# Full 128-row PE transposes for the 64-token sample tile: attention probabilities and softmax reciprocals

A Trainium2 kernel in raw Bass, reviewed for correctness before it was run.

## The reference

~~~python
import jax, jax.numpy as jnp
from jax import lax
import numpy as np
D_MODEL = 1024
BATCH = 1
SEQ = 512
DEPTH = 1
DEC_BATCH = 1
DEC_SEQ = 64
PAST_LEN = 256
CHUNK = 64
Q_BLOCK = 128
N_MEM = 256
FOX_HEADS = 8
FOX_HEAD_DIM = 64
FOX_WIDTH = FOX_HEADS * FOX_HEAD_DIM
MLA_HEADS = 8
MLA_NOPE_DIM = 64
MLA_ROPE_DIM = 32
MLA_V_DIM = 64
MLA_WIDTH = MLA_HEADS * MLA_V_DIM
MLA_Q_RANK = 384
MLA_KV_RANK = 256
MIX_WIDTH = FOX_WIDTH + MLA_WIDTH
MEM_HEADS = 4
MEM_HEAD_DIM = 128
MEM_WIDTH = MEM_HEADS * MEM_HEAD_DIM
D_FF = -(-8 * D_MODEL // (3 * 256)) * 256
ROPE_THETA = 10000.0
RMS_EPS = 1e-6
FORGET_BIAS_INIT = 3.0
FOX_SCALE = FOX_HEAD_DIM ** -0.5
MLA_SCALE = (MLA_NOPE_DIM + MLA_ROPE_DIM) ** -0.5
MEM_SCALE = MEM_HEAD_DIM ** -0.5
IN_SPLITS = (FOX_WIDTH, FOX_WIDTH, FOX_WIDTH, FOX_HEADS, MLA_Q_RANK, MLA_KV_RANK, MLA_ROPE_DIM)
IN_WIDTH = 3 * FOX_WIDTH + FOX_HEADS + MLA_Q_RANK + MLA_KV_RANK + MLA_ROPE_DIM
kernel_name = "hybrid_fox_mla_streaming_step"
def rms_norm(x, g):
    xf = x.astype(jnp.float32)
    y = xf * lax.rsqrt(jnp.mean(xf * xf, axis=-1, keepdims=True) + RMS_EPS)
    return (y * g.astype(jnp.float32)).astype(x.dtype)
def rope_tables(pos):
    half = MLA_ROPE_DIM // 2
    inv = ROPE_THETA ** (-jnp.arange(half, dtype=jnp.float32) / half)
    ang = pos.astype(jnp.float32)[:, None] * inv[None, :]
    return jnp.cos(ang), jnp.sin(ang)
def apply_rope(x, cos, sin):
    xf = x.astype(jnp.float32)
    x1, x2 = jnp.split(xf, 2, axis=-1)
    return jnp.concatenate([x1 * cos - x2 * sin, x2 * cos + x1 * sin], axis=-1).astype(x.dtype)
def attend(q, k, v, q_pos, k_pos, scale, unit, q_bias=None, k_bias=None):
    s = jnp.einsum("bqhd,bkhd->bhqk", q, k).astype(jnp.float32) * scale
    if q_bias is not None:
        s = s + jnp.swapaxes(q_bias, 1, 2)[..., :, None] - jnp.swapaxes(k_bias, 1, 2)[..., None, :]
    visible = (k_pos[None, :] // unit) <= (q_pos[:, None] // unit)
    s = jnp.where(visible, s, -jnp.inf)
    p = jax.nn.softmax(s, axis=-1).astype(v.dtype)
    return jnp.einsum("bhqk,bkhd->bqhd", p, v)
def attend_blocks(q, k, v, q_pos, k_pos, scale, unit, q_bias=None, k_bias=None):
    B, T, H, dk = q.shape
    nb = T // Q_BLOCK
    qb = jnp.swapaxes(q.reshape(B, nb, Q_BLOCK, H, dk), 0, 1)
    pb = q_pos.reshape(nb, Q_BLOCK)
    if q_bias is None:
        out = lax.map(lambda a: attend(a[0], k, v, a[1], k_pos, scale, unit), (qb, pb))
    else:
        bb = jnp.swapaxes(q_bias.reshape(B, nb, Q_BLOCK, H), 0, 1)
        out = lax.map(lambda a: attend(a[0], k, v, a[1], k_pos, scale, unit, a[2], k_bias), (qb, pb, bb))
    return jnp.swapaxes(out, 0, 1).reshape(B, T, H, v.shape[-1])
def project_mixers(h, pos, w_in, b_f, g_cq, w_uq, g_ckv):
    B, T, _ = h.shape
    z = h @ w_in
    offs = np.cumsum(IN_SPLITS)[:-1].tolist()
    q_f, k_f, v_f, f_logit, c_q, c_kv, k_r = jnp.split(z, offs, axis=-1)
    fox_q = q_f.reshape(B, T, FOX_HEADS, FOX_HEAD_DIM)
    fox_k = k_f.reshape(B, T, FOX_HEADS, FOX_HEAD_DIM)
    fox_v = v_f.reshape(B, T, FOX_HEADS, FOX_HEAD_DIM)
    logf = jax.nn.log_sigmoid((f_logit + b_f).astype(jnp.float32))
    cos, sin = rope_tables(pos)
    q_m = (rms_norm(c_q, g_cq) @ w_uq).reshape(B, T, MLA_HEADS, MLA_NOPE_DIM + MLA_ROPE_DIM)
    q_nope, q_rope = jnp.split(q_m, [MLA_NOPE_DIM], axis=-1)
    mla_q = jnp.concatenate([q_nope, apply_rope(q_rope, cos[:, None, :], sin[:, None, :])], axis=-1)
    ckv = rms_norm(c_kv, g_ckv)
    kr = apply_rope(k_r, cos, sin)
    return fox_q, fox_k, fox_v, logf, mla_q, ckv, kr
def mla_keys_values(ckv, kr, w_ukv):
    B, S, _ = ckv.shape
    kv = (ckv @ w_ukv).reshape(B, S, MLA_HEADS, MLA_NOPE_DIM + MLA_V_DIM)
    k_nope, v = jnp.split(kv, [MLA_NOPE_DIM], axis=-1)
    k = jnp.concatenate([k_nope, jnp.broadcast_to(kr[:, :, None, :], (B, S, MLA_HEADS, MLA_ROPE_DIM))], axis=-1)
    return k, v
def memory_kv(mem, g_mem_src, w_mk, w_mv):
    B, M, _ = mem.shape
    m = rms_norm(mem, g_mem_src)
    return ((m @ w_mk).reshape(B, M, MEM_HEADS, MEM_HEAD_DIM),
            (m @ w_mv).reshape(B, M, MEM_HEADS, MEM_HEAD_DIM))
def trunk_layer(x, pos, mem_k, mem_v, past, w):
    (g_mix, w_in, b_f, g_cq, w_uq, g_ckv, w_ukv, g_fox_out, g_mla_out, w_o,
     g_mem, w_mq, w_mo, g_ffn, w_gate, w_up, w_down) = w
    B, T, _ = x.shape
    h = rms_norm(x, g_mix)
    fox_q, fox_k, fox_v, logf, mla_q, ckv, kr = project_mixers(h, pos, w_in, b_f, g_cq, w_uq, g_ckv)
    if past is None:
        cum = jnp.cumsum(logf, axis=1)
        fox_o = attend_blocks(fox_q, fox_k, fox_v, pos, pos, FOX_SCALE, 1, cum, cum)
        mk, mv = mla_keys_values(ckv, kr, w_ukv)
        mla_o = attend_blocks(mla_q, mk, mv, pos, pos, MLA_SCALE, CHUNK)
    else:
        c_fk, c_fv, c_lf, c_ckv, c_kr = past
        P = c_fk.shape[1]
        k_pos = jnp.arange(P + T, dtype=jnp.int32)
        cum = jnp.cumsum(jnp.concatenate([c_lf.astype(jnp.float32), logf], axis=1), axis=1)
        fox_o = attend(fox_q, jnp.concatenate([c_fk, fox_k], axis=1), jnp.concatenate([c_fv, fox_v], axis=1),
                       pos, k_pos, FOX_SCALE, 1, cum[:, P:], cum)
        mk, mv = mla_keys_values(jnp.concatenate([c_ckv, ckv], axis=1), jnp.concatenate([c_kr, kr], axis=1), w_ukv)
        mla_o = attend(mla_q, mk, mv, pos, k_pos, MLA_SCALE, CHUNK)
    mixed = jnp.concatenate([rms_norm(fox_o.reshape(B, T, FOX_WIDTH), g_fox_out),
                             rms_norm(mla_o.reshape(B, T, MLA_WIDTH), g_mla_out)], axis=-1)
    x = x + mixed @ w_o
    q = (rms_norm(x, g_mem) @ w_mq).reshape(B, T, MEM_HEADS, MEM_HEAD_DIM)
    s = jnp.einsum("bqhd,bmhd->bhqm", q, mem_k).astype(jnp.float32) * MEM_SCALE
    p = jax.nn.softmax(s, axis=-1).astype(mem_v.dtype)
    o = jnp.einsum("bhqm,bmhd->bqhd", p, mem_v).reshape(B, T, MEM_WIDTH)
    x = x + o @ w_mo
    hf = rms_norm(x, g_ffn)
    x = x + (jax.nn.silu(hf @ w_gate) * (hf @ w_up)) @ w_down
    return x, (fox_k, fox_v, logf, ckv, kr)
def setup_inputs(seed: int = 0) -> dict:
    key = jax.random.key(seed)
    ks = iter(jax.random.split(key, 40))
    f32 = jnp.float32
    def nrm(shape, scale=1.0):
        return jax.random.normal(next(ks), shape, f32) * scale
    def gain(n):
        return 1.0 + nrm((DEPTH, n), 0.02)
    L = DEPTH
    return {
        "x_prompt": nrm((BATCH, SEQ, D_MODEL)),
        "x_sample": nrm((DEC_BATCH, DEC_SEQ, D_MODEL)),
        "mem_prompt": nrm((BATCH, N_MEM, D_MODEL)),
        "cache_fox_k": nrm((L, DEC_BATCH, PAST_LEN, FOX_HEADS, FOX_HEAD_DIM)),
        "cache_fox_v": nrm((L, DEC_BATCH, PAST_LEN, FOX_HEADS, FOX_HEAD_DIM)),
        "cache_fox_logf": jax.nn.log_sigmoid(FORGET_BIAS_INIT + nrm((L, DEC_BATCH, PAST_LEN, FOX_HEADS))),
        "cache_mla_ckv": nrm((L, DEC_BATCH, PAST_LEN, MLA_KV_RANK)),
        "cache_mla_kr": nrm((L, DEC_BATCH, PAST_LEN, MLA_ROPE_DIM)),
        "cache_mem_k": nrm((L, DEC_BATCH, N_MEM, MEM_HEADS, MEM_HEAD_DIM)),
        "cache_mem_v": nrm((L, DEC_BATCH, N_MEM, MEM_HEADS, MEM_HEAD_DIM)),
        "g_mix": gain(D_MODEL),
        "w_in": nrm((L, D_MODEL, IN_WIDTH), D_MODEL ** -0.5),
        "b_f": FORGET_BIAS_INIT + nrm((L, FOX_HEADS), 0.1),
        "g_cq": gain(MLA_Q_RANK),
        "w_uq": nrm((L, MLA_Q_RANK, MLA_HEADS * (MLA_NOPE_DIM + MLA_ROPE_DIM)), MLA_Q_RANK ** -0.5),
        "g_ckv": gain(MLA_KV_RANK),
        "w_ukv": nrm((L, MLA_KV_RANK, MLA_HEADS * (MLA_NOPE_DIM + MLA_V_DIM)), MLA_KV_RANK ** -0.5),
        "g_fox_out": gain(FOX_WIDTH),
        "g_mla_out": gain(MLA_WIDTH),
        "w_o": nrm((L, MIX_WIDTH, D_MODEL), MIX_WIDTH ** -0.5),
        "g_mem_src": gain(D_MODEL),
        "w_mk": nrm((L, D_MODEL, MEM_WIDTH), D_MODEL ** -0.5),
        "w_mv": nrm((L, D_MODEL, MEM_WIDTH), D_MODEL ** -0.5),
        "g_mem": gain(D_MODEL),
        "w_mq": nrm((L, D_MODEL, MEM_WIDTH), D_MODEL ** -0.5),
        "w_mo": nrm((L, MEM_WIDTH, D_MODEL), MEM_WIDTH ** -0.5),
        "g_ffn": gain(D_MODEL),
        "w_gate": nrm((L, D_MODEL, D_FF), D_MODEL ** -0.5),
        "w_up": nrm((L, D_MODEL, D_FF), D_MODEL ** -0.5),
        "w_down": nrm((L, D_FF, D_MODEL), D_FF ** -0.5),
        "g_final": 1.0 + nrm((D_MODEL,), 0.02),
    }
def reference(x_prompt, x_sample, mem_prompt, cache_fox_k, cache_fox_v, cache_fox_logf,
              cache_mla_ckv, cache_mla_kr, cache_mem_k, cache_mem_v,
              g_mix, w_in, b_f, g_cq, w_uq, g_ckv, w_ukv, g_fox_out, g_mla_out, w_o,
              g_mem_src, w_mk, w_mv, g_mem, w_mq, w_mo, g_ffn, w_gate, w_up, w_down, g_final):
    t_p = x_prompt.shape[1]
    t_s = x_sample.shape[1]
    past_len = cache_fox_k.shape[2]
    pos_p = jnp.arange(t_p, dtype=jnp.int32)
    pos_s = past_len + jnp.arange(t_s, dtype=jnp.int32)
    xp, xs = x_prompt, x_sample
    rows_p, rows_s, mem_p = [], [], []
    for l in range(DEPTH):
        w = (g_mix[l], w_in[l], b_f[l], g_cq[l], w_uq[l], g_ckv[l], w_ukv[l], g_fox_out[l], g_mla_out[l], w_o[l],
             g_mem[l], w_mq[l], w_mo[l], g_ffn[l], w_gate[l], w_up[l], w_down[l])
        mk_p, mv_p = memory_kv(mem_prompt, g_mem_src[l], w_mk[l], w_mv[l])
        xp, rp = trunk_layer(xp, pos_p, mk_p, mv_p, None, w)
        past = (cache_fox_k[l], cache_fox_v[l], cache_fox_logf[l], cache_mla_ckv[l], cache_mla_kr[l])
        xs, rs = trunk_layer(xs, pos_s, cache_mem_k[l], cache_mem_v[l], past, w)
        rows_p.append(rp)
        rows_s.append(rs)
        mem_p.append((mk_p, mv_p))
    y_prompt = rms_norm(xp, g_final)
    y_sample = rms_norm(xs, g_final)
    p_fox_k = jnp.stack([r[0] for r in rows_p])
    p_fox_v = jnp.stack([r[1] for r in rows_p])
    p_fox_logf = jnp.stack([r[2] for r in rows_p])
    p_mla_ckv = jnp.stack([r[3] for r in rows_p])
    p_mla_kr = jnp.stack([r[4] for r in rows_p])
    p_mem_k = jnp.stack([m[0] for m in mem_p])
    p_mem_v = jnp.stack([m[1] for m in mem_p])
    s_fox_k = jnp.stack([r[0] for r in rows_s])
    s_fox_v = jnp.stack([r[1] for r in rows_s])
    s_fox_logf = jnp.stack([r[2] for r in rows_s])
    s_mla_ckv = jnp.stack([r[3] for r in rows_s])
    s_mla_kr = jnp.stack([r[4] for r in rows_s])
    return (y_prompt, y_sample, p_fox_k, p_fox_v, p_fox_logf, p_mla_ckv, p_mla_kr, p_mem_k, p_mem_v,
            s_fox_k, s_fox_v, s_fox_logf, s_mla_ckv, s_mla_kr)
_drawn_inputs = setup_inputs
def setup_inputs(seed=0):
    import zlib
    import numpy as np
    out = dict(_drawn_inputs(seed))
    spreads = {}
    factors = {'g_cq': 5.288,
     'g_ckv': 3.034,
     'g_fox_out': 5.478,
     'g_mla_out': 5.395,
     'g_mem_src': 2.948,
     'g_mem': 8.0,
     'g_ffn': 5.029,
     'g_final': 7.551,
     'cache_mla_ckv': 8.0,
     'cache_mla_kr': 4.365}
    for name, (base, spread) in spreads.items():
        noise = np.random.default_rng([zlib.crc32(name.encode()), seed]).standard_normal(out[name].shape)
        drawn = base * np.exp(spread * noise) if base else spread * noise
        out[name] = __import__('jax').numpy.asarray(drawn.astype(out[name].dtype))
    for name, factor in factors.items():
        out[name] = (out[name] * factor).astype(out[name].dtype)
    return out
~~~

## The kernel before

This version passed the check below.

Parts that the change does not touch are left out, as marked.

~~~python
from contextlib import ExitStack
import numpy as np
import concourse.bass as bass
from concourse import mybir
F32 = mybir.dt.float32
F32R = mybir.dt.float32r
BF16 = mybir.dt.bfloat16
ALU = mybir.AluOpType
ACT = mybir.ActivationFunctionType
AX = mybir.AxisListType.X
D = 1024
TP, TS = 512, 64
T = TP + TS
HT = T // 2
PAST = 256
NK = TP + PAST + TS
HK = NK // 2
H, HD = 8, 64
QR, KVR, RD = 384, 256, 32
NM, MH, MD = 256, 4, 128
FF = 2816
KT = D // 128
FT = FF // 128
TT = 5
WB = 1024
FOX_SCALE = HD ** -0.5
MLA_SCALE = (HD + RD) ** -0.5
MEM_SCALE = MD ** -0.5
EPS = 1e-6
BIG = 3.0e38
MASKED = -1.0e30
B_G, B_CQ2, B_CKV, B_V, B_QK = 0, 4, 5, 7, 11
B_UQ = (19, 21, 22, 24)
B_KV = (20, 23)
B_WOF, B_MK, B_WOM, B_MV, B_MQ = (25, 26, 28, 30), (27, 29, 31, 33), (32, 34, 36, 38), (35, 37, 39, 41), (40, 42, 43, 44)
B_MO = 45
B_FRONT = 49
BLOCK_COLS = [768 if b < 4 or b in B_UQ else 1024 for b in range(B_FRONT)]
BLOCK_AT = [sum(BLOCK_COLS[:b]) for b in range(B_FRONT + 1)]
DOWN_K = (8, 8, 6)
TICKS = 80
LAST = 96
QK_AT = (1, 3, 5, 7, 10, 12, 15, 17, 20, 22)
UQ_AT = (25, 34, 36, 46, 50, 56, 64, 70)
KP_AT = (30, 40, 54, 60)
V_AT = ((27, 32, 33, 42, 43, 44, 45), (52, 53, 58, 59, 62, 63, 66))
RB_AT = (23, 28, 38, 48, 68, 74, 78, 86)
FC_AT = 67
FR_AT = 72
WO_AT = (76, 80, 82, 84, 88, 90, 92, 94)
CHUNKS = sorted([t + k for t in UQ_AT + KP_AT + RB_AT + WO_AT + (FR_AT,) for k in (0, 1)]
# ... lines 52 to 55 left out
FILLER_END = {14: QK_AT[1], 15: QK_AT[3], 16: QK_AT[5], 17: QK_AT[7], 18: QK_AT[9], 19: UQ_AT[1] + 1, 20: V_AT[0][6], 21: UQ_AT[3] + 1, 22: UQ_AT[5] + 1, 23: V_AT[1][6],
              24: UQ_AT[7] + 1, 25: WO_AT[1] + 1, 26: WO_AT[3] + 1, 28: WO_AT[5] + 1, 30: WO_AT[7] + 1}
G_MIX, G_CQ, G_CKV, G_OUT, G_MEM, G_FFN, G_FIN, G_SRC, G_BF = 0, 8, 11, 13, 21, 29, 37, 45, 53
C_GAIN, C_ID, C_TABQ, C_TABK, C_MASK = 0, 64, 192, 192 + T, 192 + 2 * T
C_END = C_MASK + 256
S_EPS, S_RCM, S_RC2, S_T10, S_F10, S_NMAX, S_SUM, S_RI, S_COL, S_RCC, S_MCOL, S_MRC = (
    0, 1, 6, 11, 21, 31, 36, (56, 80), 66, 71, 76, 78)
S_LSD, S_LRC = S_SUM, S_SUM + 10
def tok(tt):
    return 128 if tt < 4 else TS
def build(nc, i_, o_, cum_dram):
# ... lines 67 to 98 left out
    tabk, _ = place("tabk", [128, T], F32, c)
    rb, c = place("rb", [128, TT, 2, 64], F32, c)
    krf, c2 = place("krf", [128, NK], F32, c)
    osum, _ = place("osum", [64, T], F32, c)
# ... lines 103 to 111 left out
    pt = (pt0, pt1)
    probs, c2 = place("probs", [128, 1664], F32, xbase + 14848)
    assert c2 <= xbase + 21504
    xb, _ = place("xb", [128, KT, T], F32, xbase)
# ... lines 116 to 187 left out
    with ExitStack() as ctx:
        ps = ctx.enter_context(nc.psum_tensor("ps", [128, 8, 512], F32))
        flat = ps[:, :, :].rearrange("p a b -> p (a b)")
        def sem(name):
            return ctx.enter_context(nc.semaphore(name))
# ... lines 193 to 206 left out
        f_load = [sem("f_load0"), sem("f_load1")]
        f_hi, f_lo = sem("f_hi"), sem("f_lo")
        z_load, z_hi, z_lo = sem("z_load"), sem("z_hi"), sem("z_lo")
        f_used = [sem("f_used0"), sem("f_used1"), sem("f_used2")]
# ... lines 211 to 213 left out
        s_gain, s_c1, s_cv, s_clf = sem("s_gain"), sem("s_c1"), sem("s_cv"), sem("s_clf")
        s_init, s_mask, s_zero = sem("s_init"), sem("s_mask"), sem("s_zero")
        s_hhi, s_hlo, s_sq, s_acc = sem("s_hhi"), sem("s_hlo"), sem("s_sq"), sem("s_acc")
        s_gdone, s_cqhi, s_cqlo, s_cqsq, s_cqacc = (sem("s_gdone"), sem("s_cqhi"), sem("s_cqlo"), sem("s_cqsq"),
                                                    sem("s_cqacc"))
# ... lines 219 to 256 left out
        fox_k = i_["fox_k"].rearrange("p (k n) -> p k n", k=4)
        C1 = [(ident[:, :], i_["consts"][:, C_ID:C_ID + 128]),
              (mstage[:, :, :], i_["consts"][:, C_MASK:C_END].rearrange("p (a b) -> p a b", a=2)),
              (tabk[64:128, :], i_["consts"][64:128, C_TABK:C_TABK + T]),
# ... lines 261 to 265 left out
        PAIR_QK = (3, 0, 1, 2, 3, 0, 1, 2)
        PAIR_WOM = (3, 0, 1, 3, 0, 1, 3, 0)
        PAIR_MQ = (3, 0, 2, 2)
        PAIR_MO = (2, 1, 0, 3, 2, 1, 0, 3)
        P_AT = (0, 128, 384, 768, 1280)
# ... lines 271 to 283 left out
        T_OF = {0: 2, 1: 3, 2: 1, 3: 4}
        t_hi = [th[0][:, :, :], th[1][:, :, :], th[2][:, :, :], hhi[:, 0:4, x_high]]
        t_lo = [tl[0][:, :, :], tl[1][:, :, :], tl[2][:, :, :], hlo[:, 0:4, x_high]]
        W_X = [(t[:, 0:4, x_low], l[:, 0:4, x_low]) for t, l in ((hhi, hlo),)] + [(hhi[:, 4:8, x_low], hlo[:, 4:8, x_low])] \
            + [(t_hi[n], t_lo[n]) for n in range(4)] + [(hhi[:, 4:8, x_high], hlo[:, 4:8, x_high])]
        W_T = {2: 17, 3: 18, 4: 19, 5: 20}
        NW = FT - 2
        DOWN = [(m, c) for c in range(3) for m in range(2)] + [(m, c) for m in range(2, KT) for c in range(3)]
        DOWN_W = [128 * DOWN_K[c] for m, c in DOWN]
        V_S, V_G1, V_U2, V_U3, V_L2, V_L3, V_UH, V_U4, V_L4, V_U1, V_G2, V_GR, V_L6, V_HID = 1, 5, 6, 7, 8, 9, 10, 11, 12, 13, 14, 15, 16, 17
        V_OVER = {V_G1: 1, V_U2: 2, V_U3: 3, V_UH: 4, V_U4: 5, V_U1: 6, V_G2: 7, V_GR: 8, V_HID: 9}
        V_0, V_N = 8, 17
        V_LAST = V_0 + V_N * (NW - 1)
        W_FREE = {1: V_G2, 2: V_U2, 3: V_U3, 4: V_U4, 5: V_U1}
        W_SUM = {2: 1, 3: 3, 4: 0, 6: 2}
        W_LOW = {2: V_L2, 3: V_L3, 4: V_L4, 6: V_L6}
        W_POOL = {0: 1, 1: 2, 5: 3}
        W_BANK = (0, 1, 2, 3, 4, 5, 1)
# ... lines 302 to 332 left out
        def cols(u):
            return 128 * (u + 1) if u < 4 else PAST + TS
        def blocks(u):
            return u + 1 if u < 4 else 3
        def prob(u, w):
            return probs[0:tok(u), P_AT[u]:P_AT[u] + w]
        def kept(t, u):
            if u == 4:
                return t[:, 13 * 128:13 * 128 + 192].rearrange("p (b q) -> p b q", q=TS)
            n = u + 1
            at, skip = (128, 256) if u == 3 else (128 * u, 0)
            return t[:, at:at + 384 * n].rearrange("p (b q) -> p b q", q=384)[:, :, skip:skip + 128]
        def turned(s):
            u = s % 5
            return ps[:, 2 + s % 2, 0:blocks(u) * 128].rearrange("p (b q) -> p b q", q=128)[:, :, 0:tok(u)]
        def mkept(t, u):
            if u == 4:
                return t[:, 1024:1152].rearrange("p (b q) -> p b q", q=TS)
            return t[:, 0:1024].rearrange("p (b q) -> p b q", q=512)[:, :, 128 * u:128 * u + 128]
        def mturned(s):
            return ps[:, s % 2, 0:256].rearrange("p (b q) -> p b q", q=128)[:, :, 0:tok(s % 5)]
        def out_of(j):
            return fo[:, j, :] if j < 4 else olof[:, j, :]
# ... lines 356 to 359 left out
        def keys_of(t, half):
            return t[:, HK * half:HK * half + HK]
        @block.tensor
        def _(pe):
            def product(out, l, r, start, stop):
                (lh, ll), (rh, rl) = l, r
                nc.tensor.matmul(out, lh, rh, start=start, stop=False)
                nc.tensor.matmul(out, ll, rh, start=False, stop=False)
                return nc.tensor.matmul(out, lh, rl, start=False, stop=stop)
            def wide(pair, kn, w, x, first=True, last=True, k0=0, wait_k=None):
                for k in range(kn):
# ... lines 371 to 377 left out
            def columns(bank, source, tiles=TT, at=0):
                for tt in range(tiles):
                    mm = nc.tensor.matmul(ps[:, bank, at + tt:at + tt + 1], source[:, 128 * tt:128 * tt + 128], ones[:, 0:1],
                                          start=True, stop=True)
                return mm
            def spread(out, col, tiles):
                for tt in tiles:
                    n, at = tok(tt), 128 * (tt - tiles[0])
                    mm = nc.tensor.transpose(out[:, at:at + n], col[0:n, tt:tt + 1].to_broadcast([n, 128]), ident[0:n, 0:n])
                return mm
            x1 = (hhi, hlo)
            for b in range(4):
                for kk in range(2):
# ... lines 391 to 393 left out
                    elif k == 1 or kk == 0:
                        pe.wait_ge(f_lo, b + 1)
                    pe.wait_ge(s_hlo, k + 1)
                    for m, pair in enumerate((2, 0, 1)):
                        w = [front(b, lo, 2, 384)[:, kk, 128 * m:128 * m + 128] for lo in (0, 1)]
# ... lines 399 to 404 left out
            def full(b, pair):
                pe.wait_ge(f_lo, b + 1)
                wide(pair, KT, lambda k: [front(b, lo, KT, 128)[:, k, :] for lo in (0, 1)], x1).then_inc(f_used[b % 3], 1)
            full(B_CQ2, 3)
# ... lines 409 to 427 left out
            for c in range(4):
                b = B_V + c
                pe.wait_ge(f_lo, b + 1)
                for kk in range(2):
                    k = 2 * c + kk
                    for tt in range(TT):
                        a, n = 128 * tt, tok(tt)
                        mm = product(ps[0:n, tt, :], [t[:, k, a:a + n] for t in x1],
                                     [front(b, lo, 2, 512)[:, kk, :] for lo in (0, 1)], k == 0, k == 7)
# ... lines 437 to 454 left out
                    pe.wait_ge(s_vev, (2, 4)[i - 1])
                full(B_QK + i, PAIR_QK[i])
            def scores(s):
                c, u = s // 5, s % 5
                if u == 0 and c < H:
                    pe.wait_ge(x_qlo, c + 1)
                    pe.wait_ge(x_klo, c + 1)
                    pe.wait_ge(x_qdup, c + 1)
                    pe.wait_ge(x_kdup, c + 1)
                    pe.wait_ge(s_bias[c % 2], 32 if c < 4 else 48 if c < 6 else 64)
                elif u == 0 and c >= H:
                    m = c - H
                    pe.wait_ge(s_uqlo, m + 1)
                    pe.wait_ge(s_fev, nth(KP_AT[m // 2] + 1) + 1)
                    if m < 4:
                        pe.wait_ge(s_krc, 2 * m + 2)
                if s < 2:
                    pe.wait_ge(s_mask, 1)
                    pe.wait_ge(s_qkev, 2)
                else:
                    pe.wait_ge(s_ex, s - 1)
                n, w = tok(u), cols(u)
                r = c % 4
                out = ps[0:n, s % 2, 0:w]
                q = slice(128 * u, 128 * u + n)
                ks = slice(0, w) if u < 4 else slice(TP, NK)
                masked = c < H or u < 4
                if c < H:
                    nc.tensor.matmul(out, q1[r][:, q], k1[r][:, ks], start=True, stop=False)
                    nc.tensor.matmul(out, q2[r][:, q], k2[r][:, ks], start=False, stop=False)
                else:
                    mm = product(out, (q1[r][:, q], q2[r][:, q]), (k1[r][:, ks], k2[r][:, ks]), True, not masked)
                if masked:
                    new = slice(w - n, w) if u < 4 else slice(0, TS)
                    mm = nc.tensor.matmul(out[:, new], identb[:, 0:n], maskb[:, 0 if c < H else 1, 0:n],
                                          start=False, stop=True)
                mm.then_inc(s_qk, 1)
            def turn(s):
                u = s % 5
                n = tok(u)
                pe.wait_ge(s_ex, s + 1)
                if s < 2:
                    pe.wait_ge(s_qkev, 3)
                elif s % 2 == 0:
                    pe.wait_ge(s_pta, s // 2)
                else:
                    pe.wait_ge(s_ptv, s // 2)
                for kb in range(blocks(u)):
                    mm = nc.tensor.transpose(ps[:, 2 + s % 2, 128 * kb:128 * kb + n],
                                             probs[0:n, P_AT[u] + 128 * kb:P_AT[u] + 128 * kb + 128], ident[0:n, 0:n])
                mm.then_inc(s_tr, 1)
            def values(p):
                g, h = p // 2 % 2, 2 * p % 4
                pe.wait_ge(s_pta, 5 * p + 5)
                pe.wait_ge(s_ptv, 5 * p + 4)
                if p == 0:
                    pe.wait_ge(s_vhi, 7)
                    pe.wait_ge(s_vev, 5)
                else:
                    pe.wait_ge(s_o, p)
                if 2 * p >= H:
                    pe.wait_ge(s_fev, nth(V_AT[(2 * p - H) // 4][6]) + 1)
                for kb in range(4):
                    for e in range(2):
                        mm = nc.tensor.matmul(ps[64 * e:64 * e + 64, 4, 128 * kb:512], va[:, g, kb, h + e, :],
                                              pt[e][:, 512 * kb:512 * kb + 512 - 128 * kb], start=kb == 0, stop=kb == 3)
                    if kb == 0:
                        mm.then_inc(s_pv0, 1)
                mm.then_inc(s_pvp, 1)
            def sample_values(p):
                g, h = p // 2 % 2, 2 * p % 4
                pe.wait_ge(s_ptv, 5 * p + 5)
                for kb in range(3):
                    at = 13 * 128 + TS * kb
                    for e in range(2):
                        mm = nc.tensor.matmul(ps[64 * e:64 * e + 64, 5, 0:TS], va[:, g, 4 + kb, h + e, :], pt[e][:, at:at + TS],
                                              start=kb == 0, stop=kb == 2)
                mm.then_inc(s_pv, 1)
            def filler_bank(n):
                if n < 2:
                    pe.wait_ge(s_qkev, 1)
                else:
                    pe.wait_ge(s_fev, n - 1)
                return 6 + n % 2
            def head_part(i, bank, k0):
                b, half = B_QK + 3 + i // 2, i % 2
                c = slice(half * HT, half * HT + HT)
                for k in range(k0, k0 + 4):
                    mm = product(ps[:, bank, 0:HT], [front(b, lo, KT, 128)[:, k, :] for lo in (0, 1)],
                                 [t[:, k, c] for t in x1], k == 0, k == 7)
                return mm
            def filler(s):
                if s + 1 in QK_AT:
                    i = QK_AT.index(s + 1)
                    bank = filler_bank(nth(s + 1))
                    pe.wait_ge(f_lo, B_QK + 3 + i // 2 + 1)
                    head_part(i, bank, 0)
                if s not in CHUNKS:
                    return
                n = nth(s)
                if s in QK_AT:
                    head_part(QK_AT.index(s), 6 + n % 2, 4).then_inc(s_fdone, 1)
                    return
                bank = filler_bank(n)
                for h, at in enumerate(UQ_AT):
                    if s in (at, at + 1):
                        half, b = s - at, B_UQ[h // 2]
                        if half == 0:
                            pe.wait_ge(f_lo, b + 1)
                        c = slice(half * HT, half * HT + HT)
                        for k in range(3):
                            mm = product(ps[:, bank, 0:HT], [front(b, lo, 6, 128)[:, 3 * (h % 2) + k, :] for lo in (0, 1)],
                                         [t[:, k, c] for t in (cqhi, cqlo)], k == 0, k == 2)
                for p, at in enumerate(KP_AT):
                    if s in (at, at + 1):
                        half, b, a = s - at, B_KV[p // 2], 128 * (p % 2)
                        pe.wait_ge(f_lo, b + 1)
                        pe.wait_ge(s_kvlo, 2)
                        for k in range(2):
                            mm = product(ps[:, bank, 0:HK], [front(b, lo, 2, 512)[:, k, a:a + 128] for lo in (0, 1)],
                                         [keys_of(t[:, k, :], half) for t in (ckvhi, ckvlo)], k == 0, k == 1)
                for g, ats in enumerate(V_AT):
                    if s in ats:
                        b, t_ = B_KV[g], ats.index(s)
                        pe.wait_ge(f_lo, b + 1)
                        rows = 128 if t_ < 6 else TS
                        for k in range(2):
                            mm = product(ps[0:rows, bank, 0:256],
                                         [t[:, k, 128 * t_:128 * t_ + rows] for t in (ckvhi, ckvlo)],
                                         [front(b, lo, 2, 512)[:, k, 256:512] for lo in (0, 1)], k == 0, k == 1)
                for p, at in enumerate(RB_AT):
                    if s == at:
                        pe.wait_ge(s_rb, p + 1)
                        for tt in range(4):
                            mm = nc.tensor.transpose(ps[:, bank, 128 * tt:128 * tt + 128],
                                                     rb[:, tt, :, :].rearrange("p a b -> p (a b)"), ident[:, :])
                    elif s == at + 1:
                        mm = nc.tensor.transpose(ps[:, bank, 0:TS], rb[0:TS, 4, :, :].rearrange("p a b -> p (a b)"),
                                                 ident[0:TS, 0:TS])
                if s == FC_AT:
                    pe.wait_ge(s_oacc, 3)
                    mm = columns(bank, sqacc)
                if s == FR_AT:
                    pe.wait_ge(s_frc, 1)
                    mm = spread(ps[:, bank, :], small[:, S_RCC:S_RCC + 5], range(4))
                if s == FR_AT + 1:
                    mm = spread(ps[:, bank, :], small[:, S_RCC:S_RCC + 5], range(4, 5))
                for m, at in enumerate(WO_AT):
                    if s in (at, at + 1):
                        half, b = s - at, B_WOF[m // 2]
                        pe.wait_ge(f_lo, b + 1)
                        pe.wait_ge(s_olo, 4)
                        c = slice(half * HT, half * HT + HT)
                        for k in range(4):
                            mm = product(ps[:, bank, 0:HT], [front(b, lo, 8, 128)[:, 4 * (m % 2) + k, :] for lo in (0, 1)],
                                         [t[:, k, c] for t in x1], k == 0, k == 3)
                mm.then_inc(s_fdone, 1)
            def memory_keys(m):
                b = B_MK[m]
                pe.wait_ge(f_lo, b + 1)
                for k in range(KT):
                    mm = product(ps[:, m, 0:NM], [front(b, lo, KT, 128)[:, k, :] for lo in (0, 1)],
                                 [t[:, k, :] for t in (memh, meml)], k == 0, k == KT - 1)
                mm.then_inc(f_used[b % 3], 1)
            for s in range(LAST):
                if s < TICKS:
                    scores(s)
                if 12 <= s <= 82 and s % 10 == 2:
                    values(s // 10 - 1)
                if 12 <= s <= 83 and s % 10 == 3:
                    sample_values(s // 10 - 1)
                filler(s)
                if 2 <= s < TICKS + 2:
                    turn(s - 2)
                if s == 85:
                    pe.wait_ge(s_mmlo, 8)
                    pe.wait_ge(s_ex, TICKS)
                    memory_keys(0)
# ... lines 633 to 651 left out
            def mixed(m):
                b = B_WOM[m // 2]
                pe.wait_ge(f_lo, b + 1)
                if m == 0:
                    pe.wait_ge(s_fev, len(CHUNKS))
# ... lines 657 to 665 left out
            def memory_values(c):
                b = B_MV[c]
                pe.wait_ge(f_lo, b + 1)
                if c == 0:
                    pe.wait_ge(n_rs, 3)
# ... lines 671 to 683 left out
            def query(m, k0, k1, wait_k=None):
                b = B_MQ[m]
                if k0 == 0:
                    pe.wait_ge(f_lo, b + 1)
                for k in range(k0, k1):
                    if wait_k is not None:
# ... lines 690 to 705 left out
            def mscores(s):
                h, u = s // 5, s % 5
                n = tok(u)
                if u == 0:
                    pe.wait_ge(s_mqlo, h + 1)
# ... lines 711 to 719 left out
            def mturn(s):
                u = s % 5
                n = tok(u)
                pe.wait_ge(m_sc, s + 1)
                if s < 2:
# ... lines 725 to 727 left out
                else:
                    pe.wait_ge(m_ptv, s // 2)
                for kb in range(2):
                    mm = nc.tensor.transpose(ps[:, s % 2, 128 * kb:128 * kb + n], mprobs[0:n, u, 128 * kb:128 * kb + 128],
                                             ident[0:n, 0:n])
                mm.then_inc(m_tr, 1)
            def mvalues(h):
# ... lines 735 to 742 left out
                e = slice(128 * h, 128 * h + 128)
                for kb in range(2):
                    mm = nc.tensor.matmul(ps[:, 6, :], vmf[:, kb, e], mpt[:, 512 * kb:512 * kb + 512],
                                          start=kb == 0, stop=kb == 1)
                mm.then_inc(m_pv0, 1)
                for kb in range(2):
                    at = 1024 + TS * kb
                    mm = nc.tensor.matmul(ps[:, 7, 0:TS], vmf[:, 2 + kb, e], mpt[:, at:at + TS],
                                          start=kb == 0, stop=kb == 1)
                mm.then_inc(m_pv, 1)
            QUERY_AT = {0: (2, 0, 1), 1: (2, 1, 2), 2: (2, 2, 3), 3: (2, 3, 4), 4: (2, 4, 5), 5: (2, 5, 6), 6: (2, 6, 8),
# ... lines 754 to 767 left out
            def memout(m, k0=0, k1=4):
                b, pair = B_MO + m // 2, PAIR_MO[m]
                if k0 == 0:
                    pe.wait_ge(f_lo, b + 1)
                    if m == 0:
                        pe.wait_ge(s_mqev, 4)
# ... lines 774 to 861 left out
            def last_columns(half):
                pe.wait_ge(r_acc, 14 + 8 + half)
                for n in range(3):
                    at = half * HT + 96 * n
                    mm = nc.tensor.matmul(ps[0:96, 4 + half, n:n + 1], sqacc[:, at:at + 96], ones[:, 0:1], start=True, stop=True)
                mm.then_inc(n_col, 1)
            def last_rows(half):
                pe.wait_ge(n_rc, 6 + half)
                for n in range(3):
                    at = S_LRC + 3 * half + n
                    mm = nc.tensor.transpose(ps[:, half, 96 * n:96 * n + 96], small[0:96, at:at + 1].to_broadcast([96, 128]),
                                             ident[0:96, 0:96])
                mm.then_inc(n_row, 1)
            pe.wait_ge(r_x, 16 + KT - 2)
# ... lines 876 to 896 left out
        def _(act):
# ... lines 898 to 912 left out
            for j in range(KT):
# ... lines 914 to 920 left out
                if j == 1:
                    activation(sqacc[:, 0:T], xs[:, 0, :], ACT.Square).then_inc(s_sq, 1)
                elif j > 1:
                    need(act, s_acc, j - 3)
                    activation(tmp2[:, (j - 1) % 2, :], xs[:, j - 1, :], ACT.Square).then_inc(s_sq, 1)
            act.wait_ge(s_acc, 5)
            activation(tmp2[:, 1, :], xs[:, 7, :], ACT.Square).then_inc(s_sq, 1)
            split(3)
            split(4)
# ... lines 930 to 999 left out
            def expo(s):
                c, u = s // 5, s % 5
                n, w = tok(u), cols(u)
                act.wait_ge(s_mx, s + 1)
                need(act, s_tr, s - 4)
# ... lines 1005 to 1036 left out
            HIGH_AT = (26, 31, 41, 51, 71, 77, 81, 89)
            QUERY_HI_AT = {9: 4, 10: 5, 19: 6, 20: 7}
            KEY_HI_AT = {5: 2, 6: 3, 14: 4, 15: 5, 24: 6, 25: 7}
            SPLIT_AT = {4: 17, 8: 18, 13: 19, 18: 20, 23: 21, 36: 22, 46: 23, 48: 24, 59: 25, 67: 26, 72: 27, 82: 28, 86: 29,
# ... lines 1041 to 1255 left out
            G_END = 4 + 7 * NW
# ... lines 1257 to 1307 left out
        def _(dve):
# ... lines 1309 to 1317 left out
            def add_square(j):
                dve.wait_ge(s_sq, j + 1)
                need(dve, s_acc, j - 1)
                v.tensor_tensor(sqacc[:, 0:T], sqacc[:, 0:T], tmp2[:, j % 2, :], ALU.add).then_inc(s_acc, 1)
# ... lines 1322 to 1324 left out
            for j in range(KT):
                dve.wait_ge(s_hhi, j + 1)
                v.scalar_tensor_tensor(hlo[:, j, :], xs[:, j, :], gain(G_MIX, j), f(hhi[:, j, :]), ALU.mult, ALU.subtract)\
                    .then_inc(s_hlo, 1)
                if j >= 3:
                    add_square(j - 2)
            add_square(6)
            add_square(7)
            dve.wait_ge(s_hlo, KT)
            v.memset(vst[64:128, 6, :], 0.0).then_inc(s_init, 1)
            def cq_low(j, pair):
# ... lines 1336 to 1352 left out
            v.tensor_copy(maskb[:, :, :], mstage[:, :, :])
            v.tensor_copy(identb[:, :], ident[:, :]).then_inc(s_mask, 1)
            cq_low(2, 3)
            cq_add(2)
# ... lines 1357 to 1454 left out
            def maxima(s):
                c, u = s // 5, s % 5
                n, w = tok(u), cols(u)
                dve.wait_ge(s_qk, s + 1)
                need(dve, s_ex, s - 4)
# ... lines 1460 to 1473 left out
            def evicted(s):
# ... lines 1475 to 1506 left out
                for g, ats in enumerate(V_AT):
                    if s in ats:
                        t = ats.index(s)
                        rows = 128 if t < 6 else TS
                        dve.wait_ge(s_pv, 2 * g + 2)
                        v.tensor_copy(va[0:rows, g, t, :, :], ps[0:rows, bank, 0:256].rearrange("p (h e) -> p h e", h=4))\
# ... lines 1513 to 1538 left out
            LOW_AT = (27, 32, 42, 52, 72, 78, 82, 90)
            QUERY_DUP_AT = {9: 4, 10: 5, 19: 6, 20: 7}
            KEY_DUP_AT = {5: 2, 6: 3, 14: 4, 15: 5, 24: 6, 25: 7}
# ... lines 1542 to 1636 left out
            for s in range(5 * MH + 6):
                h, u = s // 5, s % 5
                if s < 5 * MH:
                    n = tok(u)
                    dve.wait_ge(m_qk, s + 1)
                    need(dve, m_ex, s - 4)
# ... lines 1643 to 1654 left out
                if 1 <= s < 5 * MH + 1:
                    t = s - 1
                    h, u = t // 5, t % 5
                    n = tok(u)
                    at, to = S_SUM + 10 * (h % 2) + 2 * u, S_COL + 5 * (h % 2) + u
                    dve.wait_ge(m_ex, t + 1)
# ... lines 1661 to 1830 left out
                dve.wait_ge(n_sd, 6 + half)
                v.reciprocal(small[0:96, S_LRC + 3 * half:S_LRC + 3 * half + 3], small[0:96, S_LSD + 3 * half:S_LSD + 3 * half + 3])\
                    .then_inc(n_rc, 1)
            def outputs(half, tiles):
                cc = slice(half * HT, half * HT + HT)
                dve.wait_ge(n_row, 6 + half)
                for j in tiles:
                    v.scalar_tensor_tensor(xb[:, j, cc], xb[:, j, cc], gain(G_FIN, j), ps[:, half, 0:HT], ALU.mult, ALU.mult)\
                        .then_inc(s_y, 1)
            dve.wait_ge(d_half, 1)
            residual(KT - 1, KT - 1, x_low, ps[:, 6, 0:HT], lambda a: a)
            squares(KT - 1, x_low)
            reciprocals(0)
            outputs(0, range(4))
            dve.wait_ge(g_used, 4 + 7 * NW + 3 * KT)
            residual(KT - 1, KT, x_high, ps[:, 7, 0:HT], lambda a: a)
            outputs(0, range(4, 6))
            squares(KT, x_high)
            outputs(0, range(6, 8))
            reciprocals(1)
            outputs(1, range(8))
        @block.gpsimd
        def _(pool):
            g = nc.gpsimd
            def rest(b):
                n = BLOCK_COLS[b]
                pool.wait_ge(f_hi, b + 1)
                g.tensor_tensor(wlo[:, b % 3, 0:n], wraw[:, b % 2, 0:n], f(whi[:, b % 3, 0:n]), ALU.subtract).then_inc(f_lo, 1)
            pool.wait_ge(f_hi, 1)
            g.tensor_tensor(wlo[:, 0, 384:768], wraw[:, 0, 384:768], f(whi[:, 0, 384:768]), ALU.subtract).then_inc(f_lo, 1)
            for b in range(1, 11):
                rest(b)
                if 3 <= b < 7:
                    r = b - 3
                    pool.wait_ge(f_lo, b + 1)
                    g.memset(f(q2[r][half_b(r), :]), 1.0).then_inc(s_zero, 1)
                    pool.wait_ge(s_zero, 2 * r + 1)
                    g.memset(f(k2[r][half_b(r), :]), 0.0).then_inc(s_zero, 1)
                    pool.wait_ge(s_zero, 2 * r + 2)
            rest(11)
            for j in range(2):
                pool.wait_ge(s_kvhi, j + 1)
                pool.wait_ge(s_kvst, 16)
                g.tensor_tensor(ckvlo[:, j, :], ckvf[:, j, :], f(ckvhi[:, j, :]), ALU.subtract).then_inc(s_kvlo, 1)
                rest(12 + j)
            def query_lo(c):
                a = half_a(c)
                if c in (0, 2, 4, 6):
                    pool.wait_ge(f_lo, {0: 14, 2: 16, 4: 19, 6: 21}[c])
                pool.wait_ge(x_qhi, c + 1)
                g.tensor_tensor(q1[c % 4][half_b(c), :], qt[a, :], f(q1[c % 4][a, :]), ALU.subtract).then_inc(x_qlo, 1)
                pool.wait_ge(x_qlo, c + 1)
            def key_lo(c):
                a = half_a(c)
                if c in (0, 2, 4, 6):
                    pool.wait_ge(f_lo, {0: 15, 2: 18, 4: 20, 6: 22}[c])
                pool.wait_ge(x_khi, c + 1)
                g.tensor_tensor(k2[c % 4][a, :], kt[a, :], f(k1[c % 4][a, :]), ALU.subtract).then_inc(x_klo, 1)
                pool.wait_ge(x_klo, c + 1)
            for p in range(2):
                query_lo(2 * p)
                query_lo(2 * p + 1)
                rest(14 + 2 * p)
                if p == 0:
                    key_lo(0)
                    key_lo(1)
                    rest(15)
            REST_AT = {4: 17, 8: 18, 13: 19, 18: 20, 23: 21, 36: 22, 46: 23, 48: 24, 59: 25, 67: 26, 72: 27, 82: 28, 86: 29,
                       87: 30, 92: 31, 93: 32}
            HIGH_AT = (26, 31, 41, 51, 71, 77, 81, 89)
            QUERY_LO_AT = {9: 4, 10: 5, 19: 6, 20: 7}
            KEY_LO_AT = {5: 2, 6: 3, 14: 4, 15: 5, 24: 6, 25: 7}
            RB_BUILD = (12, 26, 31, 41, 51, 70, 76, 82)
            KR_AT = (27, 32, 37, 42)
            for s in range(LAST + 1):
                if s in RB_BUILD:
                    p = RB_BUILD.index(s)
                    pool.wait_ge(s_ri, p + 1)
                    if p > 0:
                        pool.wait_ge(s_fdone, nth(RB_AT[p - 1] + 1) + 1)
                    g.tensor_copy(rb[:, :, :, :], small[:, S_RI[p % 2]:S_RI[p % 2] + 10].rearrange("p (u h) -> p u h", h=2)
                                  .unsqueeze(3).to_broadcast([128, TT, 2, 64])).then_inc(s_rb, 1)
                if s in QUERY_LO_AT:
# ... lines 1914 to 1998 left out
        def _(sp):
            def load(b):
                need(sp, f_lo, b - 1)
                n = BLOCK_COLS[b]
                sp.dma_start(wraw[:, b % 2, 0:n], i_["w_front"][:, BLOCK_AT[b]:BLOCK_AT[b] + n]).then_inc(f_load[b % 2], 16)
# ... lines 2004 to 2024 left out
            sp.wait_ge(s_init, 2)
            sp.wait_ge(s_sq, KT)
            cv = packed("fox_v", 3)
            sp.dma_start(vst[64:128, 4, :], cv[64:128, 0, :]).then_inc(s_cv, 16)
# ... lines 2029 to 2048 left out
            sp.dma_start(o_["fox_v"].rearrange("p (k n) -> p k n", k=TT)[:, 0:4, :], vst[:, 0:4, :]).then_inc(s_vst, 16)
            sp.dma_start(o_["fox_v"].rearrange("p (k n) -> p k n", k=TT)[0:TS, 4, :], vst[0:TS, 4, :]).then_inc(s_vst, 16)
            load(14)
            sp.wait_ge(s_cumd, 16)
            sp.wait_ge(s_zero, 8)
            def gate_sums(c):
                at = half_b(c).start
# ... lines 2056 to 2117 left out
            def ff_load(c, src):
                sp.dma_start(wraw[:, c % 2, 0:src.shape[1]], src).then_inc(g_load[c % 2], 16)
            sp.wait_ge(f_lo, B_FRONT)
            ff_load(0, i_["w_ff"][:, 0:WB])
            ff_load(1, i_["w_ff"][:, WB:2 * WB])
# ... lines 2123 to 2163 left out
def constants():
# ... lines 2165 to 2170 left out
    inv = np.float32(10000.0) ** (-np.arange(half, dtype=np.float32) / np.float32(half))
    pos = np.concatenate([np.arange(TP), PAST + np.arange(TS)]).astype(np.float32)
    ang = pos[:, None] * inv[None, :]
    cos, sin = np.cos(ang).astype(np.float32), np.sin(ang).astype(np.float32)
# ... lines 2175 to 2217 left out
def answers(get):
    def tokens(a, k):
        return np.ascontiguousarray(a.reshape(128, k, T).transpose(2, 1, 0).reshape(T, k * 128))
    def split(a, *tail):
        return a[0:TP].reshape((1, 1, TP) + tail), a[TP:T].reshape((1, 1, TS) + tail)
    y = tokens(get("y"), KT)
    pk, sk = split(tokens(get("fox_k"), 4), H, HD)
# ... lines 2225 to 2230 left out
    mv = get("mem_v").reshape(128, 2, 512).transpose(1, 0, 2).reshape(1, 1, NM, MH, MD)
    return (y[0:TP].reshape(1, TP, D), y[TP:T].reshape(1, TS, D), pk, pv, pf, pc, pr, mk, mv, sk, sv, sf, sc, sr)
def layout(x_prompt, x_sample, mem_prompt, cache_fox_k, cache_fox_v, cache_fox_logf, cache_mla_ckv, cache_mla_kr,
           cache_mem_k, cache_mem_v, g_mix, w_in, b_f, g_cq, w_uq, g_ckv, w_ukv, g_fox_out, g_mla_out, w_o,
# ... lines 2235 to 2242 left out
    c[0:H, G_BF] = np.asarray(b_f).reshape(-1)
    x = np.concatenate([flat2(x_prompt, TP), flat2(x_sample, TS)], 0)
    fv = flat2(cache_fox_v, PAST)
    v3 = np.zeros((384, 512), np.float32)
# ... lines 2247 to 2261 left out
OUTS = dict(y=(128, KT * T), fox_k=(128, 4 * T), fox_v=(128, TT * 512), logf=(H, T), ckv=(128, 2 * T), kr=(RD, T),
            mem_k=(128, MH * NM), mem_v=(128, 2 * 512))
def kernel(x_prompt, x_sample, mem_prompt, cache_fox_k, cache_fox_v, cache_fox_logf, cache_mla_ckv, cache_mla_kr,
# ... lines 2265 to 2272 left out
    i_ = {k: nc.dram_tensor(k, a.shape, F32, kind="ExternalInput").ap() for k, a in ins.items()}
    o_ = {k: nc.dram_tensor("out_" + k, shape, F32, kind="ExternalOutput").ap() for k, shape in OUTS.items()}
    cum = nc.dram_tensor("gate_sums", (H, 3, NK), F32, kind="Internal").ap()
# ... lines 2276 to 2279 left out
~~~

## The change

The sample tile has only 64 query tokens, so its probability transposes and its reciprocal-row transpose ran on 64 partitions with a 64-column identity. The change makes every transpose in `turn` and in the reciprocal filler a uniform 128×128 operation against the whole identity. GpSimd zeroes the unused lower half of the sample tile's probability area once during the front-block loop. TensorE waits for that zeroing before the first sample-tile transpose, and consumers still read only the 64 real columns.

~~~diff
--- before.py
+++ after.py
@@ -490,19 +490,20 @@
                                           start=False, stop=True)
                 mm.then_inc(s_qk, 1)
             def turn(s):
                 u = s % 5
-                n = tok(u)
                 pe.wait_ge(s_ex, s + 1)
+                if s == 4:
+                    pe.wait_ge(s_zero, 9)
                 if s < 2:
                     pe.wait_ge(s_qkev, 3)
                 elif s % 2 == 0:
                     pe.wait_ge(s_pta, s // 2)
                 else:
                     pe.wait_ge(s_ptv, s // 2)
                 for kb in range(blocks(u)):
-                    mm = nc.tensor.transpose(ps[:, 2 + s % 2, 128 * kb:128 * kb + n],
-                                             probs[0:n, P_AT[u] + 128 * kb:P_AT[u] + 128 * kb + 128], ident[0:n, 0:n])
+                    mm = nc.tensor.transpose(ps[:, 2 + s % 2, 128 * kb:128 * kb + 128],
+                                             probs[:, P_AT[u] + 128 * kb:P_AT[u] + 128 * kb + 128], ident[:, :])
                 mm.then_inc(s_tr, 1)
             def values(p):
                 g, h = p // 2 % 2, 2 * p % 4
                 pe.wait_ge(s_pta, 5 * p + 5)
@@ -588,10 +589,9 @@
                         for tt in range(4):
                             mm = nc.tensor.transpose(ps[:, bank, 128 * tt:128 * tt + 128],
                                                      rb[:, tt, :, :].rearrange("p a b -> p (a b)"), ident[:, :])
                     elif s == at + 1:
-                        mm = nc.tensor.transpose(ps[:, bank, 0:TS], rb[0:TS, 4, :, :].rearrange("p a b -> p (a b)"),
-                                                 ident[0:TS, 0:TS])
+                        mm = nc.tensor.transpose(ps[:, bank, 0:128], rb[:, 4, :, :].rearrange("p a b -> p (a b)"), ident[:, :])
                 if s == FC_AT:
                     pe.wait_ge(s_oacc, 3)
                     mm = columns(bank, sqacc)
                 if s == FR_AT:
@@ -1866,8 +1866,14 @@
                     g.memset(f(q2[r][half_b(r), :]), 1.0).then_inc(s_zero, 1)
                     pool.wait_ge(s_zero, 2 * r + 1)
                     g.memset(f(k2[r][half_b(r), :]), 0.0).then_inc(s_zero, 1)
                     pool.wait_ge(s_zero, 2 * r + 2)
+                if b == 7:
+                    pool.wait_ge(f_lo, b + 1)
+                    pool.wait_ge(s_sq, KT)
+                    pool.wait_ge(s_hlo, KT)
+                    g.memset(probs[TS:128, P_AT[4]:P_AT[4] + 384], 0.0).then_inc(s_zero, 1)
+                    pool.wait_ge(s_zero, 9)
             rest(11)
             for j in range(2):
                 pool.wait_ge(s_kvhi, j + 1)
                 pool.wait_ge(s_kvst, 16)
~~~

## The check

The check is the build for the chip, then a run in the instruction-level simulator with its race detector on. The run must end, and the outputs must be finite and agree with the reference within bounds. The ways it can end:

A. it passes
B. a data race: two accesses to the same memory (SBUF, PSUM or DRAM) that nothing orders, a PSUM bank conflict among them
C. a semaphore race: a wait that different increments can meet, or an increment or clear that is not ordered with a wait and can change what the wait sees
D. deadlock or hang: instructions wait on each other for ever, whether the build finds the cycle, the simulator stops, or the run times out
E. NaN or inf turns up in an output or on the way
F. wrong values: finite, but they differ from the reference by more than the check allows
G. a read of memory that was never written or still holds another tile's data, or an access out of bounds
H. the build refuses the kernel: no space, an operand or instruction that the hardware rules do not allow, or a check of the builder such as low-precision accumulation
I. the chip stops the program with an error

## The review, before the run

**Padding rows of `probs`.** For u = 4, `turn` now reads `probs[:, 1280:1664]`, three blocks of 128 columns. `prob(u, w)` covers only `tok(u)` = 64 rows, so the other 64 rows come from `g.memset(probs[TS:128, P_AT[4]:P_AT[4] + 384], 0.0)`. Rows 64..127 and columns 1280..1663 are exactly what is newly read. The u = 3 area ends at 768 + 512 = 1280, so no other probability write reaches the zeros. One memset therefore serves all sixteen heads. Columns 320..383 of rows 0..63 were already read before and are not changed.

**Order of memset and transpose.** Pool gives the ninth `s_zero` increment. The first u = 4 transpose is `turn(4)`, and `if s == 4: pe.wait_ge(s_zero, 9)` stands before it. Later sample tiles (9, 14, …) follow on the same engine. `turn(0)` to `turn(3)` read only full 128-row tiles. The ACT writes for u = 4 are on partitions 0..63, disjoint from the memset.

**Semaphore count.** `s_zero` had 4 × 2 = 8 increments. Pool waits for 8 at r = 3, b = 6, before b = 7 issues the ninth. `sp.wait_ge(s_zero, 8)` therefore cannot be met by the new increment in place of an old one.

**Deadlock.** At b = 7 Pool waits for `f_lo` 8, `s_sq` 8 and `s_hlo` 8. The first is its own `rest(7)`. ACT gives squares 1 at j = 1, 6 for j = 2..7 and 1 after the loop, 8 in all, and these precede `split(3)`. DVE gives `s_hlo` eight times in its first loop. None depends on anything Pool does after b = 7.

**Reuse of the bytes.** `probs` lies at xbase + 14848, and the memset covers xbase + 19968 to 21504. The waits cover the readers of `xs`: `s_sq` the ACT squares, `s_hlo` the DVE subtraction, and through it the ACT split. The placement of `xs`, `tmp2`, `vst` and `mstage` is not in view. A tenant of that tail still live after these two waits would be a race. `add_square(7)` reads `tmp2` after the last `s_hlo`, so `tmp2` must lie elsewhere. `xb` ends at xbase + 18432, below the zeros, so later residual work leaves them alone.

**The `rb` transpose.** `rb[:, 4, :, :]` is now read on all 128 partitions with no new memset. Pool's `g.tensor_copy(rb[:, :, :, :], small[:, S_RI…])` already wrote all 128 rows, so there is no unwritten `rb`. The values in rows 64..127 come from `small` columns S_RI+8 and +9, whose initialisation is not shown. If they were NaN, the transpose would read NaN. The earlier full-height copy passed, and the care taken over `probs` suggests `small` has a finite start. This place deserves the least trust.

**`rb` reuse.** The next build waits for `nth(RB_AT[p - 1] + 1) + 1` fillers, which includes the wider transpose. It is safe.

**PSUM.** The u = 4 output reaches column 384 of bank 2 or 3. That stays inside the bank, under the same `s_pta`/`s_ptv` waits. `turned` takes `0:tok(u)`, so columns 64..127 of each block are unread. The reciprocal filler writes 128 columns of its own bank under the same `filler_bank` wait.

**Shapes and numerics.** Input, identity and output are all 128×128 fp32. A memset at partition 64 over 64 rows has the form of the existing `vst[64:128…]` memset. Dropping `n` from `turn` leaves no use of it. Added zeros do not alter the real columns.

Chances: A 0.68, B 0.11, C 0.02, D 0.02, E 0.11, F 0.02, G 0.03, H 0.01, I 0.00.

Forecast: A

## The result

The version passed the check. It also gave the right result on a Trainium2 chip.

## An earlier try

An earlier version of this change failed with a data race:

~~~text
RaceCondition: Serialization hazard (Pool instruction with Q7 core 4 writing SBUF partitions 64-79 then Pool instruction with Q7 core 0 writing SBUF partitions 64-79): the earlier instruction is Pool instruction #29 and engine Pool is only synchronized with Pool instructions through #25 when the current instruction issues; two Q7 cores both reading, or both writing, the same 16 SBUF partitions at the same time can corrupt data and hang the Pool engine (seen on trn2 hardware). Make the Pool engine wait for the earlier instruction's completion before it issues the current one.
Earlier instruction:
I-8500 :  PL TensorTensor wait:S[f_hi]>=14 out=[dt.float32r@wlo_51_set+1024:[[3072, 128], [1, 1024]]] in=[dt.float32@wraw_49_set+1024:[[2048, 128], [1, 1024]], dt.float32@whi_50_set+1024:[[3072, 128], [1, 1024]]] op=AluOpType.subtract  update:S[f_lo]++1
Current instruction:
I-8502 :  PL Memset wait:S[s_vst]>=32 out=[dt.float32@probs_76_set+107776:[[1664, 64], [1, 384]]] mode=Const constant=0  update:S[s_zero]++1
~~~

From that version to this one:

~~~diff
--- before.py
+++ after.py
@@ -1861,18 +1861,24 @@
             for b in range(1, 11):
                 rest(b)
                 if 3 <= b < 7:
                     r = b - 3
                     pool.wait_ge(f_lo, b + 1)
                     g.memset(f(q2[r][half_b(r), :]), 1.0).then_inc(s_zero, 1)
                     pool.wait_ge(s_zero, 2 * r + 1)
                     g.memset(f(k2[r][half_b(r), :]), 0.0).then_inc(s_zero, 1)
                     pool.wait_ge(s_zero, 2 * r + 2)
+                if b == 7:
+                    pool.wait_ge(f_lo, b + 1)
+                    pool.wait_ge(s_sq, KT)
+                    pool.wait_ge(s_hlo, KT)
+                    g.memset(probs[TS:128, P_AT[4]:P_AT[4] + 384], 0.0).then_inc(s_zero, 1)
+                    pool.wait_ge(s_zero, 9)
             rest(11)
             for j in range(2):
                 pool.wait_ge(s_kvhi, j + 1)
                 pool.wait_ge(s_kvst, 16)
                 g.tensor_tensor(ckvlo[:, j, :], ckvf[:, j, :], f(ckvhi[:, j, :]), ALU.subtract).then_inc(s_kvlo, 1)
                 rest(12 + j)
             def query_lo(c):
                 a = half_a(c)
                 if c in (0, 2, 4, 6):
@@ -1881,20 +1887,18 @@
                 g.tensor_tensor(q1[c % 4][half_b(c), :], qt[a, :], f(q1[c % 4][a, :]), ALU.subtract).then_inc(x_qlo, 1)
                 pool.wait_ge(x_qlo, c + 1)
             def key_lo(c):
                 a = half_a(c)
                 if c in (0, 2, 4, 6):
                     pool.wait_ge(f_lo, {0: 15, 2: 18, 4: 20, 6: 22}[c])
                 pool.wait_ge(x_khi, c + 1)
                 g.tensor_tensor(k2[c % 4][a, :], kt[a, :], f(k1[c % 4][a, :]), ALU.subtract).then_inc(x_klo, 1)
                 pool.wait_ge(x_klo, c + 1)
-            pool.wait_ge(s_vst, 32)
-            g.memset(probs[TS:128, P_AT[4]:P_AT[4] + 384], 0.0).then_inc(s_zero, 1)
             for p in range(2):
                 query_lo(2 * p)
                 query_lo(2 * p + 1)
                 rest(14 + 2 * p)
                 if p == 0:
                     key_lo(0)
                     key_lo(1)
                     rest(15)
             REST_AT = {4: 17, 8: 18, 13: 19, 18: 20, 23: 21, 36: 22, 46: 23, 48: 24, 59: 25, 67: 26, 72: 27, 82: 28, 86: 29,
~~~

## Which parts matter

Each of these was run through the same check:

- the change without its part at lines 494 to 496 (from `n = tok(u)`) of the kernel before: passed the check
- the change without its part at lines 503 to 504 (from `mm = nc.tensor.transpose(ps[:, 2 + s % 2, 128 * kb:128 * kb + n],`) of the kernel before: gave wrong values ("output 0 (1, 512, 1024): relative error 9.933e-01 (under 2e-2 is asked for); farthest at (0, 88, 455): -20.1145076751709 for 37.37804412841797 / output 1 (1, 64, 1024): relative error 7.580e-06 (under 2e-2 is asked for); farthest at (0, 4, 488): -2.262434482574463 for -2.261967658996582 / output 2 (1, 1, 512, 8, 64): relative error 2.333e-06 (under 2e-2 is asked for); farthest at (0, 0, 446, 1, 47): 3.755006790161133 for 3.755033254623413")
- the change without its part at lines 1870 to 1870 (from `rest(11)`) of the kernel before: deadlocked ("DeadlockException: Deadlock detected! / simulate(): machine quiescent with 7 timeline(s) still parked — deadlock: /   core 0 I-5656: parked on SemWait { wait: SyncWait { sync_type: semaphore, id: 189, ant_name: Some("s_tr"), wait_mode: sem_ge_imm, wait_value: Some(5), wait_reg: None }, receive_overhead_ns: 8 }")

## Why

The change carries three risks: the new Pool memset next to other Pool work, the padding rows that the wider transposes read, and the `s_zero` count.

**The memset among Pool instructions.** The earlier try decides this one. Its memset stood after the loop that ends with `rest(12 + j)`. The first instruction in the race message waits for `S[f_hi]>=14`, and `rest(b)` waits for `b + 1`, so it is `rest(13)`. Pool core 4 writes partitions 64–79 there.

The memset starts at partition 64, and the message has core 0 writing those same partitions. The bytes differ (`wlo` against `probs`), yet the checker calls it a hazard while the earlier instruction may be unfinished. The wait that would have covered it, `pool.wait_ge(f_lo, {0: 14, ...}[c])` in `query_lo(0)`, comes only after that memset.

The final version puts `pool.wait_ge(f_lo, b + 1)` before the memset, so `rest(7)` is finished. It puts `pool.wait_ge(s_zero, 9)` after it, so `rest(8)` cannot overlap. The Trainium skill's GPSIMD page says that consecutive Pool instructions are no barrier between the Q7 cores. Dropping either wait alone was not run.

**Memset before transpose.** The added `pe.wait_ge(s_zero, 9)` states this order, but it is not the only line that gives it. The run that kept `n = tok(u)` and left the wait out passed. Pool issues `rest(8)` only after its own wait for `s_zero` 9. TensorE, in the loop over `b = B_V + c`, waits at c = 1 for `f_lo` 9, which `rest(8)` gives. That loop precedes every `turn`.

**The count.** Four trips give eight `s_zero` increments and the memset gives the ninth. With the memset part left out, the run deadlocked. TensorE reaches the wait in `turn(4)` after four turns, before that turn's `then_inc(s_tr, 1)`. No later Pool line shown increments `s_zero`. The parked instruction that was printed waits for `s_tr` 5, which fits. This run shows only that the wait cannot stand without the increment. It does not show that the zeros are needed.

**Padding rows of `probs`.** The new rows are 64–127, columns 1280–1663. The memset offset 107776 is 64 × 1664 + 1280, exactly that corner. The u = 3 area ends at 1280, so it does not overwrite the zeros. Readers take only `[:, :, 0:tok(u)]`.

**The run without the wide transpose.** The old lines use `n`, whose assignment inside `turn` was gone. Python then finds the `n` of the enclosing TensorE function, which the `a, n = 128 * tt, tok(tt)` loop leaves at 64 on its last trip, unless a line left out resets it. Prompt tiles would lose rows 64–127. The worst prompt error at token 88 fits, as does a sample output that is right to 7.6e-06. The run does not show that widening is needed; the kernel before passed without it.

**Not settled.** No run isolates the wider `rb` transpose. The result shows that its lower rows did no harm to the outputs, but what fills those `small` columns is not in view. Which earlier tenant `s_sq` and `s_hlo` protect cannot be told either, since the placements are left out. Removing those two waits was not run.

## On a chip

This version also gave the right result on a Trainium2 chip. The race message says that the Q7 overlap of the earlier try can corrupt data and hang the Pool engine on trn2 hardware, so for that hazard a correct run alone would be weak evidence. Nothing shown tells what the padding rows of `small` hold on a chip.

## The review in hindsight

The forecast was right. Three steps carried it: the match between the memset's rows and columns and what `turn` newly reads, the count of eight plus one increments on `s_zero`, and the readers' `0:tok(u)` slices.

One real gap remains. The leading `f_lo` wait was treated only as a deadlock question ("The first is its own `rest(7)`."), and the trailing wait was not discussed. The review never asked what `pool.wait_ge(f_lo, b + 1)` and the trailing `pool.wait_ge(s_zero, 9)` protect. They keep a memset that starts at partition 64 from overlapping full-height Pool instructions, the hazard on which the earlier try failed. The `query_lo` and `key_lo` code, with its waits around partition-offset instructions, shows the same habit.

The review rested the memset-to-transpose order on the `s == 4` wait, which does give it. A run without that wait also passed, since the `f_lo` waits in the value-projection loop already give the order.

Its caution about `rb` was fair, and no run isolates it.

## What to carry to other kernels

When a GpSimd instruction that starts at a partition other than 0 is put among full-height ones, check that Pool has waited for the earlier Pool instructions that may still be running and that the later ones wait for it in turn, even if they touch different buffers. When a wait for one more increment is added, check that the increment exists on every path: without the memset here the kernel deadlocked. When a local name is dropped from a nested function, look for uses left behind: the enclosing scope may supply another value without any error, and wrong numbers can follow.
